# A change to a kernel

A Trainium2 kernel in raw Bass. Each change is traced through the code before it is run; then its result is given, and at the end why.

## The inputs

From the reference program:

~~~python
D_MODEL = 1024
BATCH = 1
SEQ = 512
DEPTH = 1
DEC_BATCH = 1
DEC_SEQ = 1024
PAST_LEN = 128
HEAD_DIM = 64
N_Q_A = 8
N_KV_A = 2
GROUP_A = N_Q_A // N_KV_A
N_HEADS_B = 8
WIDTH_A = N_Q_A * HEAD_DIM
WIDTH_B = N_HEADS_B * HEAD_DIM
MIX_WIDTH = WIDTH_A + WIDTH_B
KV_WIDTH_A = N_KV_A * HEAD_DIM
IN_PROJ_WIDTH = WIDTH_A + 2 * KV_WIDTH_A + 3 * WIDTH_B
Q_BLOCK = 128
GRID_W = 64
ROPE_AXIS_DIM = HEAD_DIM // 2
ROPE_THETA = 10000.0
NA_KH = 8
NA_KW = 16
D_FF = 2816
CONV_W = 3
PLE_DIM = 256
EPS = 1e-6
kernel_name = "hymba_gqa_natten_convffn_ple_encoder"
_drawn_inputs = setup_inputs
def setup_inputs(seed: int = 0) -> dict:
    key = jax.random.key(seed)
    ks = jax.random.split(key, 24)
    f32 = jnp.float32
    def nrm(k, shape, scale):
        return jax.random.normal(k, shape, f32) * scale
    def gain(k, shape):
        return 1.0 + 0.05 * jax.random.normal(k, shape, f32)
    return {
        "x_prompt": nrm(ks[0], (BATCH, SEQ, D_MODEL), 1.0),
        "x_sample": nrm(ks[1], (DEC_BATCH, DEC_SEQ, D_MODEL), 1.0),
        "p_prompt": nrm(ks[2], (DEPTH, BATCH, SEQ, PLE_DIM), 1.0),
        "p_sample": nrm(ks[3], (DEPTH, DEC_BATCH, DEC_SEQ, PLE_DIM), 1.0),
        "attn_norm": gain(ks[4], (DEPTH, D_MODEL)),
        "w_in": nrm(ks[5], (DEPTH, D_MODEL, IN_PROJ_WIDTH), D_MODEL ** -0.5),
        "q_norm_a": gain(ks[6], (DEPTH, HEAD_DIM)),
        "k_norm_a": gain(ks[7], (DEPTH, HEAD_DIM)),
        "rpb_b": nrm(ks[8], (DEPTH, N_HEADS_B, 2 * NA_KH - 1, 2 * NA_KW - 1), 0.1),
        "out_norm_a": gain(ks[9], (DEPTH, WIDTH_A)),
        "out_norm_b": gain(ks[10], (DEPTH, WIDTH_B)),
        "w_out": nrm(ks[11], (DEPTH, MIX_WIDTH, D_MODEL), MIX_WIDTH ** -0.5),
        "ffn_norm": gain(ks[12], (DEPTH, D_MODEL)),
        "w_up": nrm(ks[13], (DEPTH, D_MODEL, 2 * D_FF), D_MODEL ** -0.5),
        "conv_w": nrm(ks[14], (DEPTH, CONV_W, 2 * D_FF), CONV_W ** -0.5),
        "conv_b": nrm(ks[15], (DEPTH, 2 * D_FF), 0.02),
        "w_down": nrm(ks[16], (DEPTH, D_FF, D_MODEL), D_FF ** -0.5),
        "ple_norm": gain(ks[17], (DEPTH, D_MODEL)),
        "w_ple_gate": nrm(ks[18], (DEPTH, D_MODEL, D_MODEL), D_MODEL ** -0.5),
        "w_ple": nrm(ks[19], (DEPTH, PLE_DIM, D_MODEL), PLE_DIM ** -0.5),
        "final_norm": gain(ks[20], (D_MODEL,)),
    }
def setup_inputs(seed=0):
    import zlib
    import numpy as np
    out = dict(_drawn_inputs(seed))
    spreads = {}
    factors = {'conv_b': 4.965, 'ple_norm': 21.724}
    for name, (base, spread) in spreads.items():
        noise = np.random.default_rng([zlib.crc32(name.encode()), seed]).standard_normal(out[name].shape)
        drawn = base * np.exp(spread * noise) if base else spread * noise
        out[name] = __import__('jax').numpy.asarray(drawn.astype(out[name].dtype))
    for name, factor in factors.items():
        out[name] = (out[name] * factor).astype(out[name].dtype)
    return out
~~~

## The kernel

This version passes the check below. Parts that the changes do not touch are left out, as marked.

~~~python
from contextlib import ExitStack
import numpy as np
import concourse.bass as bass
from concourse import mybir
F32 = mybir.dt.float32
F32R = mybir.dt.float32r
ALU = mybir.AluOpType
ACT = mybir.ActivationFunctionType
AXX = mybir.AxisListType.X
P = 128
D = 1024
KT = D // P
TP, TS = 512, 1024
T = TP + TS
GT = 512
G = T // GT
DH = 64
# ... lines 18 to 28 left out
N_IN = 18
N_OUT = 8
N_PLE = 12
OUT0 = N_IN
# ... lines 33 to 64 left out
def build(nc, a):
    ctx = ExitStack()
    with ctx:
# ... lines 68 to 93 left out
        blk = c("blk", [P])
        blk_r = c("blk_r", [P], F32R)
        neg1 = c("neg1", [1])
# ... lines 97 to 143 left out
        QS, KH, KL = ({"A": [x, y], "B": [z, y]} for x, y, z in ((QA0, Q1, QB0), (KHA0, KH1, KHB0), (KLA0, KL1, KLB0)))
        value_home = c.at
        VA = [nc.alloc_sbuf_tensor_at(f"VA{s}", [P, T // P, DH], F32, offset=value_home + 3 * KB * s) for s in range(2)]
        c = Region(value_home + 12 * KB)
        probs_home = c.at
        PT = nc.alloc_sbuf_tensor_at("PT", [P, 2, TS // P, GT], F32, offset=probs_home)
# ... lines 150 to 154 left out
        key_sum, key_part = c("key_sum", [2, GT]), c("key_part", [GT])
# ... lines 156 to 161 left out
        acc_o = [c("acc_a", [T]), c("acc_b", [T])]
# ... lines 163 to 196 left out
        PH, PL = [PH0, PH1], [PL0, PL1]
# ... lines 198 to 200 left out
        def at_least(eng, s, v):
            if not isinstance(v, int) or v > 0:
                eng.wait_ge(s, v)
        def cols(g, n=GT):
            return slice(g * n, (g + 1) * n)
        c_ld = sem("c_ld")
        w_ld = [sem("w_ld0"), sem("w_ld1")]
        w_sc = sem("w_sc")
        w_hi = sem("w_hi")
        w_lo = sem("w_lo")
        w_done = sem("w_done")
# ... lines 212 to 218 stand in the diff
                at_least(sp, w_lo, n - 1)
            src = a["w"][bass.ds(n if row is None else row, 1)].rearrange("a p n -> p (a n)")
            nc.sync.dma_start(raw[:, slot, :], src).then_inc(w_ld[slot], 16)
        def scale_weight(pool, n, slot, which, scaled):
# ... lines 223 to 225 left out
            nc.gpsimd.tensor_tensor(v, v, g, ALU.mult).then_inc(w_sc, 1)
        def landed(n, slot):
            if isinstance(n, int):
                return 16 * (n // 2 + 1)
            return (n - slot) * 8 + 16
        def split_hi(act, n, slot, scaled, more=0):
            if scaled is None:
                act.wait_ge(w_ld[slot], landed(n, slot))
            else:
                act.wait_ge(w_sc, scaled)
            at_least(act, w_done, n - 1 + more)
# ... lines 237 to 251 left out
        def rms_sums(pe, parts, bank, tail=None):
            j, last = 0, sum(n for _, _, n in parts) - 4
# ... lines 254 to 281 left out
        a_ev, b_ev = sem("a_ev"), sem("b_ev")
        q_sq, q_low, q_mean, q_std, q_rec, q_n, q_part, q_fin, blk_ok = (
            sem(f"q_{x}") for x in ("sq", "low", "mean", "std", "rec", "n", "part", "fin", "blk"))
# ... lines 285 to 288 left out
        BODIES = N_IN // 2
        PART = {(i, slot): "vqk"[(row - NA_TILES) % 3]
                for i in range(BODIES) for slot, row in ((0, 2 * i), (1, NA_TILES + i if i < NA_TILES else 2 * i + 1))
                if slot or i >= NA_TILES}
        ROW = {(i, slot): (2 * i + slot if i >= NA_TILES else NA_TILES + i) for i, slot in PART}
        HALF_EV, HALF_HI, HALF_LO, HALF_ST = (a_ev, b_ev), (a_hi, b_hi), (a_lo, b_lo), (st_a, st_b)
        def splits_before(i, slot):
            return sum(PART[x] != "v" for x in PART if x[1] == slot and x[0] < i)
        def stores_before(i, slot):
            return sum(16 if PART[x] == "v" else 32 for x in PART if x[1] == slot and x[0] < i)
# ... lines 299 to 302 left out
        def group_ready(eng, n, g):
            if g == 2:
                eng.wait_ge(w_done, n + 1)
            elif isinstance(n, int) and n < 2:
                eng.wait_ge(p_rdy, 2 * g + n + 1)
            else:
                eng.wait_ge(p_rdy, 2 * n + g + 1)
# ... lines 310 to 314 left out
        def first_part_ready(eng, by_part, whole, n, k):
            if k == KT - 1:
                eng.wait_ge(whole, n + 1)
            else:
                eng.wait_ge(by_part, 2 * k + n + 1)
# ... lines 320 to 375 left out
        def s1_pool(pool):
            nc.gpsimd.memset(warm[:], 0.0).then_inc(begun, 1)
            pool.sem_inc(w_sc, 2)
# ... lines 379 to 483 left out
        def s1_scalar(act):
# ... lines 485 to 513 left out
            def square(i, g):
                act.wait_ge(a_ev, i * 3 + g + 1)
# ... lines 516 to 574 left out
            nc.scalar.activation(blk_r[:], blk[:], ACT.Copy).then_inc(blk_ok, 1)
# ... lines 576 to 579 left out
        def s1_vector(dve):
# ... lines 581 to 592 left out
            def out_a(i, g):
                group_ready(dve, i * 2, g)
                at_least(dve, q_n, (i - 1) * 3 + g + 1)
                nc.vector.tensor_tensor(qs[:, g, :], ps[:, g, :], rstd[:, cols(g)], ALU.mult).then_inc(a_ev, 1)
# ... lines 597 to 607 left out
            def rotary(i, g):
# ... lines 609 to 619 left out
                nc.vector.tensor_tensor(oq[:, cols(g)], qt[:, 0, :], qt[:, 1, :], ALU.add).then_inc(q_fin, 1)
# ... lines 621 to 633 left out
            def out_plain(i, g, slot):
                group_ready(dve, i * 2 + slot, g)
                if g == 0:
                    at_least(dve, HALF_ST[slot], stores_before(i, slot))
# ... lines 638 to 647 left out
            def body(i):
# ... lines 649 to 664 left out
                if i < BODIES - 1:
# ... lines 666 to 700 left out
            for i in range(1, BODIES):
                body(i)
        t_ld, tab = ([sem(f"{x}{s}") for s in range(2)] for x in ("t_ld", "tab"))
        q_ld, k_ld = ({kind: [sem(f"{x}{kind}{s}") for s in range(2)] for kind in "AB"} for x in ("q_ld", "k_ld"))
        v_ld = {kind: sem(f"v_ld{kind}") for kind in "AB"}
        all_stored = sem("all_stored")
        zeroed, pe_passed, dve_passed, sp_passed = (sem(x) for x in ("zeroed", "pe_passed", "dve_passed", "sp_passed"))
        s_rdy, m_done, e_done = sem("s_rdy"), sem("m_done"), sem("e_done")
        t_rdy, t_free = ([sem(f"{x}{b}") for b in range(2)] for x in ("t_rdy", "t_free"))
        ri_ok, r_rdy, pv_done, o_copy, o_sum, o_done, o_sq, o_acc, v_rdy, v_free = (
            sem(x) for x in ("ri_ok", "r_rdy", "pv_done", "o_copy", "o_sum", "o_done", "o_sq", "o_acc", "v_rdy", "v_free"))
        T_FREE = ACC_FREE_O = V_FREE = 1
        O_FREE = E_FREE = 2
# ... lines 714 to 721 stand in the diff
            return p * sum(UNIT_BLOCKS) + FIRST_BLOCK[b]
        def next_unit(p, b):
            return (p, b + 1) if b < 5 else (p + 1, 0)
        def every_unit(eng, phase, squares):
            for b in range(2):
                phase(0, b, (0, b - 1) if b else None, (0, b + 1))
            with eng.Fori(0, NPAIR_A - 1) as i:
# ... lines 729 to 752 left out
        def places(w):
            b0, b1 = split_blocks(w)
            return sorted((kb, kn, n) for n, (kb, kn) in enumerate(b0 + b1))
# ... lines 756 to 761 left out
        def keys_landed(kind, p):
            return 96 if kind == "A" else (p - NPAIR_A) * 48 + 64
        def queries_landed(kind, p):
            return p * 96 + 96 if kind == "A" else (p - NPAIR_A) * 48 + 64
        def load_piece(kind, name, row, s, dst, done):
            if kind == "B":
                nc.sync.dma_start(dst, piece(name, row, s)).then_inc(done, 16)
                return
            for half in range(2):
                src = a[name][bass.ds(row, 1), cols(2 * half + s, DH // 2), :].rearrange("a p n -> p (a n)")
                nc.sync.dma_start(dst[cols(half, DH // 2), :], src).then_inc(done, 16)
        def piece(name, row, s):
            return a[name][bass.ds(row, 1), cols(s, DH), :].rearrange("a p n -> p (a n)")
        def load_queries(kind, i, s):
            row = QROW[kind](i)[0]
            for half, name in enumerate(("qkh", "qkl")):
                load_piece(kind, name, row, s, QS[kind][s][cols(half, DH), :], q_ld[kind][s])
            load_piece(kind, "qkh", row, s, (Q2 if kind == "B" else Q2A)[s][0:DH, :], q_ld[kind][s])
        def load_keys(kind, i, s):
            row = QROW[kind](i)[1]
            for half in range(2):
                load_piece(kind, "qkh", row, s, KH[kind][s][cols(half, DH), :], k_ld[kind][s])
            load_piece(kind, "qkl", row, s, KL[kind][s][0:DH, :], k_ld[kind][s])
        def load_masks(s):
            nc.sync.dma_start(Q2[s][DH:P, :], a["na_mask"][0:DH]).then_inc(q_ld["B"][s], 16)
            nc.sync.dma_start(KL["B"][s][DH:P, :], a["na_mask"][DH:P]).then_inc(k_ld["B"][s], 16)
# ... lines 788 to 798 left out
        def value_src(b):
            return ps[:, TBANK + b, 0:6 * DH].rearrange("p (a c) -> p a c", c=DH)
        def value_part(block):
            return flat(VF[block][:]), ps[:, VBANK, :]
        def read_out(kind, p, m, before, middle):
            if m == 2 and before == "B" and not middle:
# ... lines 805 to 811 left out
        def new_values(kind, p, m, after, values_b, mine=range(VBLOCKS)):
# ... lines 813 to 815 left out
            if m == V_FIRST and after == "B" and 0 in mine:
                values_b(p + 1, 0)
        def every_pair(eng, step):
            def steps(kind, p, i, ms, before, after):
                for m in ms:
                    step(kind, p, i, m, before, after)
            steps("B", NPAIR_A, 0, range(LAP), "A", "B")
            with eng.Fori(0, NPAIR_B - 1) as i:
# ... lines 824 to 829 left out
        def s2_sync(sp):
            def load_table(i, s):
                if not isinstance(i, int) or i or s:
                    sp.wait_ge(tab[1 - s], i + s)
                    sp.sem_inc(sp_passed, 1)
                row = RPB_PADDED[1]
                for r in range(NA_ROWS):
                    src = bass.AP(tensor=a["rpb_tensor"], offset=(i * 2 + s) * (RPB_PADDED[0] * row) + row * r,
                                  ap=[[1, NA_COLS], [row, TAB_ROWS], [1, TAB_COLS]])
                    nc.sync.dma_start(TR[cols(r, NA_COLS), :, :], src).then_inc(t_ld[s], 16)
            def scored(p, s):
                sp.wait_ge(s_rdy, p * ITEMS + 12 * (s + 1))
            def scored_a(p, s):
                sp.wait_ge(st_rdy, p * sum(UNIT_BLOCKS) + sum(UNIT_BLOCKS[:3]) * (s + 1))
            load_keys("A", 0, 1)
            load_queries("A", 0, 1)
            load_weight(sp, OUT0, 0)
            load_weight(sp, OUT0 + 1, 1)
            sp.wait_ge(st_a, stores_before(BODIES, 0))
            sp.wait_ge(st_b, stores_before(BODIES, 1))
            sp.sem_inc(all_stored, 1)
# ... lines 851 to 856 left out
            load_table(0, 0)
            with sp.Fori(1, NPAIR_A) as i:
                for s in range(2):
# ... lines 860 to 869 stand in the diff
                load_values("B", i)
# ... lines 871 to 887 stand in the diff
                pool.wait_ge(t_ld[s], (i + 1) * (16 * NA_ROWS))
                if not isinstance(i, int) or i:
                    pool.wait_ge(m_done, i * ITEMS + ((NPAIR_A - 1) * ITEMS + 12 * (s + 1)))
# ... lines 891 to 893 left out
                nc.gpsimd.tensor_tensor(by_key, mirrored, neg1[:].unsqueeze(1).unsqueeze(1).to_broadcast([P, TAB_ROWS // VROWS, TAB_COLS, VROWS]),
                                        ALU.mult).then_inc(tab[s], 1)
            def add(half, p, g):
                pool.wait_ge(o_sq, p * G + g + 1)
                pool.wait_ge(o_acc, p * G + g + ACC_FREE_O)
                v = acc_o[half][:, cols(g)]
# ... lines 900 to 906 stand in the diff
                    one = PT[:, b % 2, 0, :] if kb == 1 else acc
                    nc.gpsimd.tensor_tensor(acc, one, PT[:, b % 2, kb, :], ALU.add).then_inc(p_sum, 1)
                if isinstance(p, int) and (p, b) == (0, 1):
                    scale_weight(pool, OUT0, 0, 1, OUT0 + 1)
                    scale_weight(pool, OUT0 + 1, 1, 1, OUT0 + 2)
                if isinstance(p, int) and (p, b) == (NPAIR_A - 1, 3):
                    table(0, 0)
            def squares(p, b):
                if b == 6:
                    add(0, p, 0)
                if b == 7:
                    add(0, p, 1)
                    add(0, p, 2)
            every_unit(pool, phase, squares)
            for g in range(G):
                add(0, NPAIR_A - 1, g)
            table(0, 1)
            with pool.Fori(0, NPAIR_B - 1) as i:
                add(1, i + NPAIR_A, 0)
                table(i + 1, 0)
                add(1, i + NPAIR_A, 1)
                add(1, i + NPAIR_A, 2)
                table(i + 1, 1)
            for g in range(G - 1):
                add(1, NPAIR - 1, g)
        def s2_tensor(pe):
            def values(kind, p, s):
                pe.wait_ge(v_ld["A"], 16)
                for b in range(2):
                    pe.wait_ge(t_free[b], fills(kind, p, ("V", s)) - 1 + T_FREE)
                    pe.sem_inc(pe_passed, 1)
                    for j in range(6):
                        mm = nc.tensor.transpose(ps[:, TBANK + b, cols(j, DH)], vraw[cols(s, DH), cols(6 * b + j, P)],
                                                 ident[cols(s, DH), cols(s, DH)])
                    mm.then_inc(t_rdy[b], 1)
            def values_b(p, block):
# ... lines 943 to 946 left out
                for j, left in enumerate(NA_LEFT):
# ... lines 948 to 950 left out
            def scores_b(p, m):
                s, g, t, _ = item(m)
                block, w = window("B", m)
                if m % 12 == 0:
                    pe.wait_ge(q_ld["B"][s], queries_landed("B", p))
                    pe.wait_ge(k_ld["B"][s], keys_landed("B", p))
# ... lines 957 to 962 left out
                nc.tensor.matmul(out, Q2[s][:, at:at + P].bitcast(F32R), keys(KL["B"][s]), start=False, stop=True).then_inc(s_rdy, 1)
            def max_pass(p, b, t):
                s, g = divmod(b, 3)
                k0, w = window("A", 4 * b)
                if b % 3 == 0 and t == 0:
                    pe.wait_ge(q_ld["A"][s], queries_landed("A", p))
                    pe.wait_ge(k_ld["A"][s], keys_landed("A", p))
                if not (isinstance(p, int) and p == 0 and b == 0 and t < 2):
# ... lines 971 to 973 left out
                    mm = nc.tensor.matmul(ps[:, 2 * (t % 2) + c0 // GT, :], q, KH["A"][s][:, k0 + c0:k0 + c0 + GT].bitcast(F32R),
                                          start=True, stop=True)
# ... lines 976 to 981 left out
            def first_pass(p, b, kb):
                s, g = divmod(b, 3)
                k = window("A", 4 * b)[0] + kb * P
                pe.wait_ge(a_exp, blocks_before(p, b) + (kb + 1))
                nc.tensor.matmul(ps[:, 4 + kb % 2, :], KH["A"][s][:, k:k + P].bitcast(F32R), QS["A"][s][:, cols(g)].bitcast(F32R),
                                 start=True, stop=False)
            def second_pass(p, b, kb):
                s, g = divmod(b, 3)
                k = window("A", 4 * b)[0] + kb * P
                if kb == 0:
                    pe.wait_ge(row_ok, p * 6 + (b + 1))
                nc.tensor.matmul(ps[:, 4 + kb % 2, :], KL["A"][s][0:DH + 1, k:k + P].bitcast(F32R), Q2A[s][0:DH + 1, cols(g)].bitcast(F32R),
# ... lines 994 to 1000 stand in the diff
                mm.then_inc(pv_done, 1)
            def phase(p, b, before, after):
                n = UNIT_BLOCKS[b]
                s = b // 3
                def another(t):
                    if after:
                        max_pass(*after, t)
                    elif t < 2:
                        scores_b(NPAIR_A, t)
                first_pass(p, b, 0)
                first_pass(p, b, 1)
# ... lines 1012 to 1025 stand in the diff
                        pe.wait_ge(zeroed, 6)
                    sums(*before)
                pe.wait_ge(o_done, p * 6 + (b + 1))
                for kb in range(n):
                    pe.wait_ge(a_exp, blocks_before(p, b) + (kb + 1 + E_FREE))
                    for half in range(2):
                        nc.tensor.matmul(bank[cols(half, DH), 0:HALF_Q], VA[s][:, window("A", 4 * b)[0] // P + kb, :],
                                         PT[:, b % 2, kb, cols(half, HALF_Q)], start=kb == 0, stop=kb == n - 1)
                if after:
                    max_rows(*after)
            def turn(kind, p, m):
# ... lines 1037 to 1039 left out
                for kb, kn in key_blocks(w):
                    mm = nc.tensor.transpose(ps[0:kn, TBANK + m % 2, cols(kb, P)], probs(m, w)[:, kb * P:kb * P + kn], ident[:, :])
                mm.then_inc(t_rdy[m % 2], 1)
            def norm_row(kind, p, b):
                pe.wait_ge(ri_ok, p * 6 + b + 1)
                pe.wait_ge(o_done, p * 6 + b + O_FREE)
                for t in range(4):
                    mm = nc.tensor.matmul(ps[cols(t % 2, DH), RBANK, cols(t // 2, P)], rinv[:, b % 2, t:t + 1].to_broadcast([P, DH]),
                                          ident[:, :], start=True, stop=True)
                mm.then_inc(r_rdy, 1)
            def weigh_both(p, b, m, before):
# ... lines 1051 to 1053 left out
                if m < 12 and m % 4 == 0:
                    pe.wait_ge(v_free, value_fills(p, sum(KEY_BLOCKS[m // 4])) + V_FREE)
# ... lines 1056 to 1058 left out
                for kb, kn in key_blocks(w):
                    for half in range(2):
                        mm = nc.tensor.matmul(ps[cols(half, DH), PVBANK_B[b % 2], cols((m // 2) % 2, P)], VF[first + kb][0:kn, (m + half) % 4, cols(s, DH)],
                                              PF[0:kn, (m // 2) % 2, kb, cols(half, P)],
                                              start=kb == 0, stop=kb == len(key_blocks(w)) - 1)
                return mm
            def weigh_step(kind, p, m, before=None):
                if m % 2 == 1:
                    mm = weigh_both(p, (m - 3) // 4, m - 3, before)
                    if m % 4 == 1:
                        mm.then_inc(pv_done, 1)
            def step(kind, p, i, m, before, after):
                if before == "A" and m == 1:
                    sums(p - 1, 5)
                if i is not None:
# ... lines 1074 to 1076 left out
                    elif after:
# ... lines 1078 to 1080 left out
                if m >= 3:
                    weigh_step(kind, p, m, before)
                elif before == "B":
                    weigh_step(before, p - 1, m + ITEMS)
                if m % 4 == 0 and m:
                    norm_row(kind, p, m // 4 - 1)
                if m == 0 and before == "B":
# ... lines 1088 to 1101 stand in the diff
            values_b(NPAIR_A, 0)
            every_pair(pe, step)
        def s2_scalar(act):
            def values(p, s):
# ... lines 1106 to 1117 left out
                _, w = window(kind, m)
                act.wait_ge(t_rdy[b], fills(kind, p, ("T", m)))
                nc.scalar.activation(turned_dst_b(m, w), turned_src(b, len(key_blocks(w))), ACT.Copy).then_inc(t_free[b], 1)
            def spread_copy(p, b):
# ... lines 1122 to 1127 stand in the diff
                if after:
                    row_copy(*after)
            def row_copy(p, b):
                s, g = divmod(b, 3)
                act.wait_ge(row_t, p * 6 + (b + 1))
                nc.scalar.activation(Q2A[s][DH:DH + 1, cols(g)].bitcast(F32R), ps[DH:DH + 1, ROW_BANK, :], ACT.Copy, scale=-1.0).then_inc(row_ok, 1)
# ... lines 1134 to 1136 left out
            def step(kind, p, i, m, before, after):
# ... lines 1138 to 1147 left out
                elif after:
                    exps(after, p + 1, m + 2 - ITEMS)
                if after is None and m in (6, 10):
                    n = OUT0 + m // 10
                    split_hi(act, n, n % 2, n + 1)
                if after is None and m in (15, 17):
                    ahead_hi(m == 17)
                new_values(kind, p, m, after, values_b, (0, 2, 4))
                if m % 4 == 0 and m:
                    spread_copy(p, m // 4 - 1)
                if m == 0 and before == "B":
                    spread_copy(p - 1, 5)
                if m == 1 and before == "A":
# ... lines 1161 to 1172 left out
                act.wait_ge(o_done, p * 6 + (3 + g + 1 + O_FREE))
                act.wait_ge(o_acc, p * G + g + ACC_FREE_O)
                src = H[:, bass.ds(p, 1), cols(g)].rearrange("p a n -> p (a n)")
                nc.scalar.activation(sqo[:], src, ACT.Square).then_inc(o_sq, 1)
# ... lines 1177 to 1183 stand in the diff
            values_b(NPAIR_A, 0)
            every_pair(act, step)
        def s2_vector(dve):
            def values(p, s):
# ... lines 1188 to 1192 left out
            def row_max(kind, p, m):
                s, g, t, _ = item(m)
                _, w = window(kind, m)
                if kind == "A":
                    dve.wait_ge(s_rdy, p * ITEMS + (m + 1))
                    nc.vector.tensor_reduce(nmax[:, m:m + 1], score_bank(m, w), AXX, ALU.min).then_inc(m_done, 1)
                    return
                dve.wait_ge(e_done, p * ITEMS + m - 1)
                dve.wait_ge(s_rdy, p * ITEMS + m + 1)
                if m % 12 == 0:
                    dve.wait_ge(tab[s], p - NPAIR_A + 1)
                dve.sem_inc(dve_passed, 1)
                at = table_col(t) * VROWS
                bias = TE[s][:, TAB_BLOCK0[g]:TAB_BLOCK0[g] + w // P, at:at + P]
                nc.vector.tensor_tensor_reduce(out=by_block(SC[:, m % 2, 0:w]), in0=by_block(ps[:, m % 2, 0:w]), in1=bias, scale=1.0,
                                               scalar=3e38, op0=ALU.add, op1=ALU.min,
                                               accum_out=nmax[:, m:m + 1]).then_inc(m_done, 1)
# ... lines 1210 to 1216 left out
            def out(kind, p, b):
                s, g = divmod(b, 3)
                rows = cols(s, DH)
                if kind == "B":
                    dve.wait_ge(pv_done, p * 6 + b + 1)
                    dve.wait_ge(o_copy, p * 6 + b + 1)
                    dst = H[rows, bass.ds(p, 1), cols(g)].rearrange("p a n -> p (a n)")
                    dst = dst.rearrange("p (r t c) -> p t r c", r=NA_ROWS, c=NA_COLS)
                    for half, done in enumerate((o_sum, o_done)):
                        v, r = (x.rearrange("p (t r c) -> p t r c", t=2, c=NA_COLS)
                                for x in (ps[cols(half, DH), PVBANK_B[b % 2], 0:2 * P], rspread[cols(half, DH), :]))
                        nc.vector.tensor_tensor(dst[:, half::2], v, r, ALU.mult).then_inc(done, 1)
                    return
                rec = rspread[:] if b % 2 else osum[:, 0:HALF_Q]
                bank = ps[:, UNIT_BANK[b % 2], :]
                dve.wait_ge(pv_done, p * 6 + (b + 1))
                nc.vector.reciprocal(rec, bank[:, HALF_Q:GT]).then_inc(ri_ok, 1)
                dve.wait_ge(ri_ok, p * 6 + (b + 1))
                for half, done in enumerate((o_sum, o_done)):
                    at = slice(GT * g + HALF_Q * half, GT * g + HALF_Q * (half + 1))
                    dst = H[rows, bass.ds(p, 1), at].rearrange("p a n -> p (a n)")
                    nc.vector.tensor_tensor(dst, bank[cols(half, DH), 0:HALF_Q], rec[cols(half, DH)], ALU.mult).then_inc(done, 1)
            def phase(p, b, before, after):
                n = UNIT_BLOCKS[b]
                for t in range(4):
                    if after:
# ... lines 1243 to 1255 stand in the diff
                over = read_out(kind, p, m, before, False)
                if i is not None:
                    if after is None and m == 18:
                        dve.wait_ge(oh_hi, 1)
# ... lines 1260 to 1262 left out
                    if after is None and m in (8, 12):
                        n = OUT0 + m // 12
                        split_lo(dve, n, n % 2)
                    if m + 2 < ITEMS:
                        row_max(kind, p, m + 2)
                    elif after:
                        row_max(after, p + 1, m + 2 - ITEMS)
                    if m % 2 == 1:
# ... lines 1271 to 1289 stand in the diff
            sem(x) for x in ("r_free", "r_t", "r_s", "h_up", "h_sq", "h_acc", "acc_zero"))
        o_rdy = sem("o_rdy")
        n_n, n_hi, n_lo, c_ok, tap, gl_ok, mul_ok, m_st = (
            sem(x) for x in ("n_n", "n_hi", "n_lo", "c_ok", "tap", "gl_ok", "mul_ok", "m_st"))
# ... lines 1294 to 1318 left out
        def s3_sync(sp):
# ... lines 1320 to 1322 left out
            for i in range(N_OUT // 2):
                load_weight(sp, i * 2 + (OUT0 + 2), 0)
                load_weight(sp, i * 2 + (OUT0 + 3), 1)
# ... lines 1326 to 1346 left out
        def s3_pool(pool):
# ... lines 1348 to 1351 left out
            def body(i, last=False):
                for second in range(2):
                    if not last:
                        scale_weight(pool, i * 2 + (OUT0 + 2 + second), second, 1, None)
                    for g in range(G):
# ... lines 1357 to 1359 left out
                        nc.gpsimd.tensor_tensor(rstd_h[:, cols(g)], rstd_h[:, cols(g)], sqh[:, (3 * second + g) % 2, :],
                                                ALU.add).then_inc(h_acc, 1)
# ... lines 1362 to 1365 left out
        def last_out_ready(eng, g):
            if g < 2:
                eng.wait_ge(o_rdy, 2 * LAST_M + g + 1)
            else:
                eng.wait_ge(w_done, OUT0 + N_OUT)
        def first_order(g):
            return range(KT) if g else FIRST_ORDER
        def s3_tensor(pe):
            def spread(n):
                rms_spread(pe, G + 1, ROWS_IN_TURN[n], G + n + 1, 7 - n % 2, G + n - 1 if n > 1 else None)
            def first_tile_out():
                pe.wait_ge(w_lo, OUT0 + 1)
# ... lines 1378 to 1405 left out
            def last_tile():
                pe.wait_ge(w_lo, OUT0 + N_OUT)
# ... lines 1408 to 1420 left out
            pe.wait_ge(w_lo, OUT0 + LAST_M)
# ... lines 1422 to 1509 left out
        def s3_vector(dve):
# ... lines 1511 to 1519 left out
            def merge(i, second, g):
# ... lines 1521 to 1523 left out
                for half in range(2):
                    nc.vector.tensor_tensor(to[:, g % 2, half, :], ps[:, 2 * g + half, :],
                                            acc_o[half][:, cols(g)], ALU.mult).then_inc(r_free, 1)
                dve.wait_ge(r_free, c * 2 + 2)
                nc.vector.tensor_tensor(to[:, g % 2, 0, :], to[:, g % 2, 0, :], to[:, g % 2, 1, :],
                                        ALU.add).then_inc(r_t, 1)
# ... lines 1530 to 1533 left out
                nc.vector.tensor_tensor(h, h, to[:, g % 2, 0, :], ALU.add).then_inc(h_up, 1)
# ... lines 1535 to 1694 left out
        def s4_pool(pool):
# ... lines 1696 to 1715 left out
            nc.gpsimd.tensor_tensor(v, v, gains[:, 3, :].unsqueeze(2).to_broadcast([P, KT, P]), ALU.mult).then_inc(w_sc, 1)
# ... lines 1717 to 1835 left out
        def end_ready(eng, g, m):
            if m == KT - 1:
                eng.wait_ge(w_done, down_tile(g, LAST_J) + 1)
            else:
                eng.wait_ge(e_rdy, (KT - 1) * g + m + 1)
        def s4_scalar(act):
# ... lines 1842 to 1941 left out
            for g in range(G):
                for j in range(3, NJ):
# ... lines 1944 to 1948 left out
                    if g == 0 and j in (16, 17):
                        x = j - 16
                        if x:
                            act.wait_ge(w_sc, FF0 + 1)
# ... lines 1953 to 1971 left out
        def s4_vector(dve):
# ... lines 1973 to 1983 left out
            def taps(j, gate, xs):
# ... lines 1985 to 1987 left out
                for x in xs:
# ... lines 1989 to 1993 left out
                    nc.vector.scalar_tensor_tensor(buf[:, to_], src[:, from_], convw[:, bass.ds(f, 1), w:w + 1].rearrange("p a b -> p (a b)"),
                                                   buf[:, to_], ALU.mult, ALU.add).then_inc(tap, 1)
# ... lines 1996 to 1999 left out
            def combine(j, x):
# ... lines 2001 to 2008 left out
                nc.vector.tensor_tensor(out, one, ps[:, bank, :], ALU.add).then_inc(combo, 1)
# ... lines 2010 to 2078 left out
            def added(g, m):
                end_ready(dve, g, m)
                h = H[:, m, cols(g)]
                nc.vector.tensor_tensor(h, h, ps[:, END_BANKS[m], :], ALU.add).then_inc(e_add, 1)
# ... lines 2083 to 2113 left out
        def gate_ready(eng, q, x):
            s, g = UNITS[q][x]
            if g == G - 1:
                eng.wait_ge(w_done, PLE0 + 3 * q + 2 + s + W_SHIFT)
            else:
                eng.wait_ge(gt_rdy, 4 * q + sum(y[1] < G - 1 for y in UNITS[q][:x + 1]))
# ... lines 2120 to 2122 left out
        def s5_sync(sp):
            for n in range(PLE0 + 2, NW):
                load_weight(sp, n, n % 2, row=n - PLE0 + PLE_ROW)
            for g in range(G):
                for m in range(KT):
                    if m < Y_DVE[g]:
                        sp.wait_ge(y_dve, sum(Y_DVE[:g]) + m + 1)
                    else:
                        sp.wait_ge(y_pool, KT * g - sum(Y_DVE[:g]) + m - Y_DVE[g] + 1)
                    nc.sync.dma_start(a["yT"][cols(m, P), cols(g)], H[:, m, cols(g)]).then_inc(stored, 16)
            sp.wait_ge(stored, 16 * KT * G)
        def s5_pool(pool):
# ... lines 2135 to 2139 left out
            for g in range(1, G):
                pool.wait_ge(st_ok, ROW6 + g + 1)
                pool.wait_ge(y_act, KT * (g + 1) - sum(Y_DVE[:g + 1]))
# ... lines 2143 to 2256 left out
        def s5_vector(dve):
# ... lines 2258 to 2261 left out
            def unit(q, x, early=None, late=None):
# ... lines 2263 to 2287 left out
                nc.vector.tensor_tensor(h, h, gate_t[:], ALU.add).then_inc(g_up, 1)
# ... lines 2289 to 2294 left out
                nc.vector.tensor_tensor(acc_h[:, cols(g)], acc_h[:, cols(g)], bank, ALU.add).then_inc(g_acc, 1)
# ... lines 2296 to 2335 left out
        def _(sp):
            s1_sync(sp)
            end_stage(sp, 0)
            s2_sync(sp)
            s3_sync(sp)
            s4_sync(sp)
            s5_sync(sp)
# ... lines 2343 to 2348 stand in the diff
            s4_pool(pool)
            s5_pool(pool)
# ... lines 2351 to 2357 stand in the diff
            s5_tensor(pe)
# ... lines 2359 to 2365 stand in the diff
            s5_scalar(act)
# ... lines 2367 to 2373 stand in the diff
            s5_vector(dve)
ROTARY = np.array([n // 32 % 2 * DH + n % 32 // 16 * 32 + n // DH * 16 + n % 16 for n in range(P)])
def shape_constants():
    f = np.float32
    k = np.arange(P)
    out = {"ident": np.eye(P, dtype=f), "ones_d": np.full((P, 1), 1.0 / D, f),
           "ones_half": np.full((P, 1), 2.0 / D, f), "eps": np.full((P, 1), EPS, f),
           "blk": np.where(k[:, None] // 32 % 2 == k[None, :] // 32 % 2, f(1.0 / DH), f(0)).astype(f)}
    t = np.arange(TS)
    freqs = (10000.0 ** (-np.arange(0, DH // 2, 2, dtype=f) / f(DH // 2))).astype(f)
    pos = np.where((ROTARY[:, None] % DH) < DH // 2, (t // GRID)[None, :], (t % GRID)[None, :]).astype(f)
    ang = pos * freqs[k % 16][:, None]
    out["rope_c"], out["rope_s"] = np.cos(ang).astype(f), np.where(k[:, None] < DH, np.sin(ang), -np.sin(ang)).astype(f)
    t = np.arange(T)
    r_q = np.where(t < TP, 0, NA_ROWS * ((t - TP) // GT)) + t % P // NA_COLS
    c_q = t % GT // P * NA_COLS + t % NA_COLS
    r_k = np.where(t < TP, 0, -TP // GRID) + t // BLOCK_KEYS * VROWS + t % VROWS
    c_k = t % BLOCK_KEYS // VROWS
    rows = np.where(t < TP, TP, TS) // GRID
# ... lines 2393 to 2395 left out
    j = np.arange(DH)[:, None]
# ... lines 2397 to 2401 left out
def layout(x):
# ... lines 2403 to 2410 left out
    pair = np.concatenate([np.concatenate([np.arange(DH) + DH * i, np.arange(DH) + DH * (i + 4)]) for i in range(4)])
# ... lines 2412 to 2415 left out
    order = [y for two in zip(head, plain[:NA_TILES]) for y in two] + plain[NA_TILES:]
# ... lines 2417 to 2428 left out
        both = np.concatenate([tile(w_ple, P * (2 * q + m) + k) for m in range(2)], 1)
# ... lines 2430 to 2467 left out
~~~

## The check

Each version is built for the chip and then run in the instruction-level simulator with its race detector on. The run must end, and the outputs must be finite and agree with the reference within bounds. A version can fail by a data race, a semaphore race, a deadlock, NaN or inf, wrong values, a read of memory that it has not written, or a refusal by the build. The simulator fills memory that was never written with NaN and refuses most reads of bytes that still belong to an earlier tile. The race detector takes semaphore waits and drains, with what follows from them, as order. Queue order serves between TensorE's matmuls and transposes, except in the row-tile case below; on another engine it does not order a compute instruction's write after an earlier compute instruction's read, whatever the distance. It also counts as data races, when nothing orders them, two engines on one PSUM bank and 32-partition quadrant, reads included; two matmuls from different row tiles of one tiling mode into one bank and quadrant; and two Pool instructions in which different Q7 cores both read or both write the same 16 partitions, the cores being counted from each operand's start partition. A wait on an engine's compute instruction covers its earlier compute instructions. Most reads of SBUF or PSUM bytes last written under another tensor's name are refused, padding included.

## Change 1, to the kernel above

~~~diff
--- before.py
+++ after.py
@@ -212,7 +212,11 @@
         stage_end = [sem("stage_end")]
         stored = sem("stored")
         def end_stage(eng, k):
+            leave_stage(eng, k)
+            stage_left(eng, k)
+        def leave_stage(eng, k):
             eng.drain().then_inc(stage_end[k], 1)
+        def stage_left(eng, k):
             eng.wait_ge(stage_end[k], 5)
         def load_weight(sp, n, slot, wait=True, row=None):
             if wait:
@@ -714,8 +718,12 @@
         st_rdy, a_exp, row_t, row_ok, p_sum, d_sum = (sem(x) for x in ("st_rdy", "a_exp", "row_t", "row_ok", "p_sum", "d_sum"))
         UNIT_BLOCKS = [TP // P, TS // P, TS // P] * 2
         FIRST_BLOCK = [sum(UNIT_BLOCKS[:b]) for b in range(6)]
-        FIRST_SUM = [sum(n - 3 for n in UNIT_BLOCKS[:b]) for b in range(6)]
-        POOL_SUMS = sum(n - 3 for n in UNIT_BLOCKS)
+        POOL_ADDS = [n - 1 if n == TP // P else n - 3 for n in UNIT_BLOCKS]
+        FIRST_SUM = [sum(POOL_ADDS[:b]) for b in range(6)]
+        POOL_SUMS = sum(POOL_ADDS)
+        DVE_ADDS = [n - 1 - k for n, k in zip(UNIT_BLOCKS, POOL_ADDS)]
+        FIRST_D = [sum(DVE_ADDS[:b]) for b in range(6)]
+        DVE_SUMS = sum(DVE_ADDS)
         HALF_Q = GT // 2
         UNIT_BANK, ROW_BANK = (6, 7), 2
         def blocks_before(p, b):
@@ -860,10 +868,10 @@
                     scored_a(i - 1, s)
                     load_queries("A", i, s)
             scored_a(NPAIR_A - 1, 1)
-            load_table(0, 1)
             load_queries("B", 0, 1)
             load_keys("B", 0, 1)
             load_masks(1)
+            load_table(0, 1)
             with sp.Fori(1, NPAIR_B) as i:
                 sp.wait_ge(v_rdy, value_fills(i + (NPAIR_A - 1), VBLOCKS))
                 sp.sem_inc(sp_passed, 1)
@@ -871,17 +879,20 @@
                 for s in range(2):
                     scored(i + (NPAIR_A - 1), s)
                     sp.sem_inc(sp_passed, 1)
-                    load_table(i, s)
                     load_queries("B", i, s)
                     load_keys("B", i, s)
-        def s2_pool(pool):
+                    load_table(i, s)
+        def s2_presets(pool):
             for s, count in ((o_done, O_FREE), (o_acc, ACC_FREE_O), (t_free[0], T_FREE), (t_free[1], T_FREE), (v_free, V_FREE),
                              (a_exp, E_FREE), (e_done, NPAIR_A * ITEMS), (r_rdy, NPAIR_A * 6), (o_copy, NPAIR_A * 6)):
                 pool.sem_inc(s, count)
-            one_row = slice(DH, DH + 1)
-            for n, (v, value) in enumerate(((KL["A"][0][one_row, :], 1.0), (blk[:], 1.0), (KL["A"][1][one_row, :], 1.0), (neg1[:], -1.0),
-                                            (acc_o[0][:], 0.0), (acc_o[1][:], 0.0))):
-                at_least(pool, zeroed, n)
+            pool.wait_ge(w_sc, OUT0)
+            pool.wait_ge(k_ld["A"][0], keys_landed("A", 0))
+            nc.gpsimd.memset(KL["A"][0][DH:DH + 1, :], 1.0).then_inc(zeroed, 1)
+        def s2_pool(pool):
+            for n, (v, value) in enumerate(((blk[:], 1.0), (KL["A"][1][DH:DH + 1, :], 1.0), (neg1[:], -1.0),
+                                            (acc_o[0][:], 0.0), (acc_o[1][:], 0.0)), 1):
+                pool.wait_ge(zeroed, n)
                 nc.gpsimd.memset(v, value).then_inc(zeroed, 1)
             pool.wait_ge(zeroed, 6)
             def table(i, s):
@@ -900,7 +911,7 @@
                 nc.gpsimd.tensor_tensor(v, v, sqo[:], ALU.add).then_inc(o_acc, 1)
             def phase(p, b, before, after):
                 acc = key_sum[:, b % 2, :]
-                for kb in range(1, UNIT_BLOCKS[b] - 2):
+                for kb in range(1, POOL_ADDS[b] + 1):
                     pool.wait_ge(a_exp, blocks_before(p, b) + (kb + 1 + E_FREE))
                     if kb > 1:
                         pool.wait_ge(p_sum, p * POOL_SUMS + (FIRST_SUM[b] + kb - 1))
@@ -994,7 +1005,10 @@
                                  start=False, stop=True).then_inc(st_rdy, 1)
             def sums(p, b):
                 bank = ps[:, UNIT_BANK[b % 2], :]
-                pe.wait_ge(d_sum, p * 12 + (2 * b + 2))
+                if DVE_ADDS[b]:
+                    pe.wait_ge(d_sum, p * DVE_SUMS + (FIRST_D[b] + 2))
+                else:
+                    pe.wait_ge(p_sum, p * POOL_SUMS + (FIRST_SUM[b] + POOL_ADDS[b]))
                 for half in range(2):
                     mm = nc.tensor.matmul(bank[cols(half, DH), HALF_Q:GT], blk[:, 0:DH], key_sum[:, b % 2, cols(half, HALF_Q)],
                                           start=True, stop=True)
@@ -1012,14 +1026,14 @@
                 another(0)
                 second_pass(p, b, 0)
                 second_pass(p, b, 1)
-                if n == 4:
-                    another(1)
+                another(1)
                 for kb in range(2, n):
                     first_pass(p, b, kb)
                     second_pass(p, b, kb)
-                    if kb % 2 == 1:
-                        for t in (2, 3) if n == 4 else (kb // 2,):
-                            another(t)
+                    if kb in (3, 5):
+                        another(kb // 2 + 1)
+                if n == 4:
+                    another(3)
                 bank = ps[:, UNIT_BANK[b % 2], :]
                 if before:
                     if isinstance(p, int) and (p, b) == (0, 1):
@@ -1088,14 +1102,16 @@
                     norm_row(before, p - 1, 5)
                 if i is not None:
                     new_values(kind, p, m, after, values_b)
+            pe.wait_ge(a_ev, 3 * BODIES)
             max_pass(0, 0, 0)
             max_pass(0, 0, 1)
+            pe.wait_ge(b_ev, 3 * BODIES)
             values("A", 0, 0)
             max_pass(0, 0, 2)
             max_pass(0, 0, 3)
             values("A", 0, 1)
             max_rows(0, 0)
-            pe.wait_ge(zeroed, 2)
+            pe.wait_ge(zeroed, 1)
             for b in range(2):
                 pe.wait_ge(t_free[b], 2 + T_FREE)
             every_unit(pe, phase, lambda p, b: None)
@@ -1122,6 +1138,8 @@
                 act.wait_ge(r_rdy, p * 6 + b + 1)
                 nc.scalar.activation(rspread[:], ps[:, RBANK, 0:2 * P], ACT.Copy).then_inc(o_copy, 1)
             def phase(p, b, before, after):
+                if isinstance(p, int) and (p, b) == (0, 1):
+                    act.wait_ge(all_stored, 1)
                 for kb in range(UNIT_BLOCKS[b]):
                     act.wait_ge(st_rdy, blocks_before(p, b) + (kb + 1))
                     nc.scalar.activation(PT[:, b % 2, kb, :], ps[:, 4 + kb % 2, :], ACT.Exp, scale=-1.0).then_inc(a_exp, 1)
@@ -1177,7 +1195,7 @@
             values(0, 0)
             values(0, 1)
             row_copy(0, 0)
-            act.wait_ge(all_stored, 1)
+            stage_left(act, 0)
             every_unit(act, phase, squares)
             for m in range(2):
                 exps("B", NPAIR_A, m)
@@ -1243,13 +1261,15 @@
                         row_max("A", after[0], 4 * after[1] + t)
                     elif t < 2:
                         row_max("B", NPAIR_A, t)
-                done = blocks_before(p, b) + (n + E_FREE)
-                dve.wait_ge(a_exp, done)
-                nc.vector.tensor_tensor(key_part[:], PT[:, b % 2, n - 2, :], PT[:, b % 2, n - 1, :], ALU.add).then_inc(d_sum, 1)
-                dve.wait_ge(d_sum, p * 12 + (2 * b + 1))
-                dve.wait_ge(p_sum, p * POOL_SUMS + (FIRST_SUM[b] + n - 3))
-                nc.vector.tensor_tensor(key_sum[:, b % 2, :], key_sum[:, b % 2, :], key_part[:], ALU.add).then_inc(d_sum, 1)
-                if before:
+                if DVE_ADDS[b]:
+                    dve.wait_ge(a_exp, blocks_before(p, b) + (n + E_FREE))
+                    nc.vector.tensor_tensor(key_part[:], PT[:, b % 2, n - 2, :], PT[:, b % 2, n - 1, :], ALU.add).then_inc(d_sum, 1)
+                    dve.wait_ge(d_sum, p * DVE_SUMS + (FIRST_D[b] + 1))
+                    dve.wait_ge(p_sum, p * POOL_SUMS + (FIRST_SUM[b] + POOL_ADDS[b]))
+                    nc.vector.tensor_tensor(key_sum[:, b % 2, :], key_sum[:, b % 2, :], key_part[:], ALU.add).then_inc(d_sum, 1)
+                if isinstance(p, int) and (p, b) == (0, 1):
+                    dve.wait_ge(all_stored, 1)
+                if before and after:
                     out("A", *before)
             def step(kind, p, i, m, before, after):
                 own = kind if m > 2 else before
@@ -1271,19 +1291,19 @@
                         turned(kind, p, m)
                 if over and own == "B":
                     out("B", *over)
-                if before == "A" and m == 1:
-                    out("A", p - 1, 5)
+                if before == "A" and m in (0, 2):
+                    out("A", p - 1, 4 + m // 2)
                 if i is not None:
                     if m % 4 == 2:
                         inverse(p, m // 4)
                     new_values(kind, p, m, after, values_b, (1, 3, 5))
             row_max("A", 0, 0)
             row_max("A", 0, 1)
+            row_max("A", 0, 2)
             values(0, 0)
-            row_max("A", 0, 2)
             row_max("A", 0, 3)
             values(0, 1)
-            dve.wait_ge(all_stored, 1)
+            stage_left(dve, 0)
             every_unit(dve, phase, lambda p, b: None)
             every_pair(dve, step)
         r_free, r_t, r_s, h_up, h_sq, h_acc, acc_zero = (
@@ -2343,6 +2363,7 @@
         @block.gpsimd
         def _(pool):
             s1_pool(pool)
+            s2_presets(pool)
             end_stage(pool, 0)
             s2_pool(pool)
             s3_pool(pool)
@@ -2351,7 +2372,7 @@
         @block.tensor
         def _(pe):
             s1_tensor(pe)
-            end_stage(pe, 0)
+            leave_stage(pe, 0)
             s2_tensor(pe)
             s3_tensor(pe)
             s4_tensor(pe)
@@ -2359,7 +2380,7 @@
         @block.scalar
         def _(act):
             s1_scalar(act)
-            end_stage(act, 0)
+            leave_stage(act, 0)
             s2_scalar(act)
             s3_scalar(act)
             s4_scalar(act)
@@ -2367,7 +2388,7 @@
         @block.vector
         def _(dve):
             s1_vector(dve)
-            end_stage(dve, 0)
+            leave_stage(dve, 0)
             s2_vector(dve)
             s3_vector(dve)
             s4_vector(dve)
~~~

### Trace

1. The hunks, in order.
- `end_stage` is split into `leave_stage` (drain, +1 on `stage_end`) and `stage_left` (wait for 5).
- `POOL_ADDS`, `DVE_ADDS`, `FIRST_D`, `DVE_SUMS` replace the fixed counts for `p_sum` and `d_sum`.
- `load_table` moves behind the query, key and mask loads (`TR`, `t_ld`, `tab`).
- `s2_presets`: presets and the `KL["A"][0]` row memset run before Pool's drain; `zeroed` order stays KL0, `blk`, KL1, `neg1`, `acc_o`.
- Pool adds run to `POOL_ADDS[b]`; `sums` waits on `d_sum` or `p_sum`.
- TensorE `another(t)` is rescheduled (banks 0 to 3).
- TensorE start gains `a_ev` and `b_ev` waits; `zeroed` 2 becomes 1.
- ScalarE and VectorE: `all_stored` moves into phase (0,1), `stage_left` takes its place.
- VectorE: adds conditional, `out("A")` skipped when `after` is None and issued in `step` at m 0 and 2; `row_max` 2 precedes `values(0, 0)`.
- TensorE, ScalarE, VectorE only leave stage 0; Sync and Pool still wait.

2. Counts. `UNIT_BLOCKS` = [4,8,8,4,8,8]. `POOL_ADDS` = [3,5,5,3,5,5], sum 26, `FIRST_SUM` = [0,3,8,13,16,21]. `DVE_ADDS` = [0,2,2,0,2,2], sum 8, `FIRST_D` = [0,0,2,4,4,6]. Unit (0,0): Pool adds kb 1 to 3, `sums` waits `p_sum` 3. Unit (0,1): VectorE waits `d_sum` 1 and `p_sum` 8, `sums` waits `d_sum` 2. Unit (3,5): `d_sum` 24+6+2 = 32 = 4×8. The counts agree.

3. Does Pool overwrite `key_sum[:, b % 2]` while `sums` of unit b-2 reads it? Pool's first add waits `a_exp` for kb 1 of unit b, which follows `st_rdy` from a matmul of phase b; `sums(b-2)` was issued in phase b-1. The Trainium skill, "TensorE: Matmul & The Clock Gate", states that matmuls start and end in program order, so that wait covers the read.

4. Is `key_part` rewritten under its reader? Writers are now units 1, 2, 4, 5. For unit 4 the write waits `a_exp`, behind matmuls of phase 4; `sums(2)` in phase 3 waited `d_sum` FIRST_D[2]+2. For unit 2 after unit 1: `sums(1)` is issued in phase 2 after all its score matmuls, so its `d_sum` wait does not pass through `a_exp` to cover the read by unit 1's second add. Another path: phase 1 on VectorE then runs `out("A", 0, 0)`, whose `dve.wait_ge(ri_ok, ...)` waits on a later VectorE instruction and covers the add. For unit 5 after unit 4, `out` of unit 3 in phase 4 does the same; in the last pair phase 4 still has `after`. Closed by `ri_ok`.

5. Reuse of `PT[:, b % 2]`. Exp of unit b+2, kb 0, waits `st_rdy` behind `sums(b)` in phase b+1, which waited for the last add of unit b, on Pool or VectorE. TensorE's own PV reads precede those matmuls too. Ordered.

6. `another`. For n = 8: t = 0, 1, then kb 3 gives 2, kb 5 gives 3. For n = 4: 0, 1, kb 3 gives 2, the tail gives 3. Each t once, in order. `max_pass` t = 1 uses banks 2 and 3, and `ROW_BANK` is 2, read by `row_copy(p, b)`. `another(1)` follows `second_pass(p, b, 0)` and its `pe.wait_ge(row_ok, p * 6 + (b + 1))`, so the bank is free. The waits of `max_pass` for t ≥ 2 are left out.

7. The delayed `out("A")`, p = 3 taken as the last A pair. Phase (3,5) on TensorE waits `o_done` p*6+6; with `O_FREE` 2 that is `out` of unit (3,3), done in VectorE phase 4. `out(3,4)` comes at step m = 0 and needs `pv_done` from `sums(3,4)` in phase 5. `out(3,5)` at m = 2 needs `sums(p - 1, 5)` at TensorE step m = 1. VectorE step 1 work (`turned`) and step 2 `row_max` precede it; they need TensorE steps that never wait `o_done` before `norm_row` at m = 4. That waits `o_done` p*6+0+2 with p = 4, both late outs. No cycle. Unit 5's `rec` is `rspread`; `spread_copy` at m = 4 writes it behind `r_rdy` from `norm_row`, thus after `out(3,5)`. The waits of `weigh_both` for `PVBANK_B` with `before` "A" are left out. `inverse` at m = 2 increments `ri_ok`, apparently; it is issued after `out(3,5)`, so the count order holds.

8. `load_table` order. `load_table(0,1)` waits `tab[0]` 1, given in Pool phase (3,3). Pool `table(i+1, s)` waits `t_ld`; Sync reaches it after `scored` and plain loads. The table needs nothing that the loads block. `TR` reuse keeps its `tab[1 - s]` wait.

9. Presets. `s2_presets` waits `k_ld["A"][0]` at 96 before Pool's drain, so those loads must be issued in `s1_sync`; `s2_sync` loads only s = 1, which fits, though that body is left out. The memset touches partition 64, one Q7 core, after `w_sc` 18 covers Pool's own earlier work. Which stage 1 tensor shares those bytes is left out; the DMA into rows 0 to 63 of the same tensor has landed. Presets now precede the drain; the engines that wait on them may start early.

10. Semaphore race on presets? `t_free` at `T_FREE`: TensorE `values` waits `fills - 1 + T_FREE`, met by the preset alone for the first fill, since copies follow `t_rdy`. `max_pass(0,0,0)` waits `k_ld`, not Pool. `a_exp` 1 and 2 can be met only by the preset, exps following `stage_left(act, 0)`. `e_done`, `r_rdy`, `o_copy`, `o_done` get other increments only after `stage_left`, which covers Pool's drain. `t_free[0]` copies cannot precede its preset, because TensorE waits for it.

11. `zeroed`. `second_pass` on s = 0 reads the KL0 row: `zeroed` 1. `blk` and KL1 are read after `pe.wait_ge(zeroed, 6)` at phase (0,1), before `sums` and before unit 3. The `blk` memset follows Pool's full `end_stage`.

12. TensorE without the barrier. `max_pass(0,0,0)` writes bank 0 and t = 1 bank 2; `out_a` reads banks 0 to 2 and `a_ev` 27 covers it. Transposes into `TBANK` follow `b_ev` 27. Banks 4 and 5 come after both. Stage 1's ScalarE reads of the mean bank and the `TBANK` value are left out; ScalarE's `values` copies, issued after its drain, are covered by the `t_free` waits before `every_unit`.

13. Writes before `stage_left`: `VA`, `nmax`, the `Q2A[0]` row, each after the writer's own drain only. Their overlap with stage 1 buffers depends on placements left out. `PT[:, 0]` is written after the barrier but before `all_stored`; `PT[:, 1]` and `H` wait for it. `key_sum[:, 0]` on Pool formerly followed `all_stored` through `a_exp` and no longer does; whether store sources lie under `PT[:, 0]` or `key_sum[:, 0]` is not printed.

14. No printed line yields a fault. The riskiest accesses are the early PSUM writes, closed by `pe.wait_ge(a_ev, 3 * BODIES)` and `b_ev`, and the early SBUF writes of step 13, where a data race remains possible. The forecast is a pass.

Verdict before the run: it passes the check (chance of passing: 57 in 100).

### Result

The version passed the check. It also gave the right result on a Trainium2 chip.

## Why change 1 passed

A near version failed with a data race:

~~~text
RaceCondition: Serialization hazard (Pool instruction with Q7 core 4 writing SBUF partitions 64-79 then Pool instruction with Q7 core 0 writing SBUF partitions 64-79): the earlier instruction is Pool instruction #52 and engine Pool is only synchronized with Pool instructions through #50 when the current instruction issues; two Q7 cores both reading, or both writing, the same 16 SBUF partitions at the same time can corrupt data and hang the Pool engine (seen on trn2 hardware). Make the Pool engine wait for the earlier instruction's completion before it issues the current one.
Earlier instruction:
[cut]
~~~

From that version to this one:

~~~diff
--- before.py
+++ after.py
@@ -887,4 +887,5 @@
                              (a_exp, E_FREE), (e_done, NPAIR_A * ITEMS), (r_rdy, NPAIR_A * 6), (o_copy, NPAIR_A * 6)):
                 pool.sem_inc(s, count)
+            pool.wait_ge(w_sc, OUT0)
             pool.wait_ge(k_ld["A"][0], keys_landed("A", 0))
             nc.gpsimd.memset(KL["A"][0][DH:DH + 1, :], 1.0).then_inc(zeroed, 1)
~~~

The weak place is the `KL["A"][0][DH:DH + 1, :]` memset, which the change moves ahead of Pool's drain. In the kernel before the change it stood in `s2_pool`, behind `end_stage(pool, 0)`, whose drain ordered it after all of stage 1's Pool work.

The deciding rule comes from the check and the message. Two Pool instructions may not write the same 16 partitions from different Q7 cores without a wait or an explicit drain between them, and cores are counted from each operand's start partition. The memset starts at partition 64, so it is core 0 on partitions 64-79, where an operand starting at partition 0 has core 4. Shared bytes are not required.

`pool.wait_ge(w_sc, OUT0)` keeps it right. `OUT0` is 18, and `split_hi` waits `n + 1` = 19 for weight 18, so 18 is stage 1's last count. Without that line Pool was synchronized only through #50. The later instruction is the memset, the only Pool instruction between the added line and the drain. The earlier one, #52, is cut from the message and is likely a `scale_weight` multiply. The `k_ld` wait alone did not order them.

The Trainium skill, "GPSIMD Engine Reference", agrees that consecutive Pool instructions are no barrier. The near version on a chip: not run.

The trace in hindsight. The trace reached the pass without naming the cross-core hazard. Step 9 cited the closing line, "`w_sc` 18 covers Pool's own earlier work", but step 14 ranked other accesses as riskiest. One phrase is false: step 13 has the early writes "each after the writer's own drain only", while `row_max` also waits `s_rdy` before it writes `nmax`, and `row_copy` waits `row_t` before it writes the `Q2A[0]` row. The counts of steps 2, 6, 7 and 12 recount (26, 8, 32, 27).

Several steps rested on left-out lines or a guess: step 7 (four A pairs, `inverse`, and "never wait `o_done`" before m = 4, while `weigh_both` runs at m = 3 with unprinted waits), step 9 (`s1_sync`), step 10 (`fills`), steps 12 and 13 (banks, placements). The pass settles for the checker the doubts on early PSUM writes, `PT[:, 0]` and `key_sum[:, 0]`.

To carry over. When a Pool write that starts at a partition other than 0 is moved ahead of a drain, check that Pool first waits on the completion of its last earlier instruction over those 16 partitions, even if the tensors differ. Recount that semaphore's value to see that it reaches the last one.
